# A change to a kernel

A Trainium2 kernel in Tile. Each change is traced through the code before it is run; then its result is given, and at the end why.

## The inputs

From the reference program:

~~~python
D_MODEL = 1024
BATCH = 1
SEQ = 1024
DEPTH = 1
HEAD_DIM = 64
A_Q_HEADS = 8
A_KV_HEADS = 2
A_WIDTH = A_Q_HEADS * HEAD_DIM
A_KV_WIDTH = A_KV_HEADS * HEAD_DIM
WINDOW = 128
BLOCK = 128
B_WIDTH = 256
B_BLOCKS = 4
B_BLOCK_DIM = B_WIDTH // B_BLOCKS
CONV_WIDTH = 4
LRU_C = 8.0
C_HEADS = 4
C_WIDTH = C_HEADS * HEAD_DIM
DECAY_RANK = 32
AICL_RANK = 32
VRES_RANK = 16
C_SHIFT_WIDTH = 3 * C_WIDTH + DECAY_RANK + AICL_RANK
GN_EPS = 64e-5
D_MIX = A_WIDTH + B_WIDTH + C_WIDTH
SPLIT_SIZES = (A_WIDTH, A_KV_WIDTH, A_KV_WIDTH, A_WIDTH,
               B_WIDTH, B_WIDTH,
               C_SHIFT_WIDTH, C_WIDTH)
D_IN = sum(SPLIT_SIZES)
LN_EPS = 1e-5
ALPHA = (2 * DEPTH) ** 0.25
BETA = (8 * DEPTH) ** -0.25
_first_inputs = first_inputs
_narrow_inputs = first_inputs
DEPTH_2 = 2
N_A = DEPTH_2 // 2
N_B = DEPTH_2 - N_A
N_META = 16
POOL_WINDOWS = (2, 4, 8, 16)
N_POOL_GROUPS = len(POOL_WINDOWS)
POOL_GROUP_DIM = D_MODEL // N_POOL_GROUPS
N_HEADS = 8
QK_NOPE_DIM = 128
def setup_inputs(seed=0):
    out = dict(first_inputs(seed))
    for name, value in second_inputs(seed + 1).items():
        if name != "x":
            out[name + "_2"] = value
    return out
def setup_inputs(seed=0):
    import zlib
    import numpy as np
    out = dict(_drawn_inputs(seed))
    spreads = {}
    factors = {'attn_sinks': 3.326,
     'meta_tokens_2': 3.48,
     'a_norm_2': 3.158,
     'a_scale_2': 3.119,
     'b_norm_2': 8.0,
     'b_q_norm_2': 8.0,
     'kv_norm_2': 8.0,
     'kv_lat_norm_2': 8.0,
     'router_g_bias_2': 22.047,
     'router_e_bias_2': 6.861}
    for name, (base, spread) in spreads.items():
        noise = np.random.default_rng([zlib.crc32(name.encode()), seed]).standard_normal(out[name].shape)
        drawn = base * np.exp(spread * noise) if base else spread * noise
        out[name] = __import__('jax').numpy.asarray(drawn.astype(out[name].dtype))
    for name, factor in factors.items():
        out[name] = (out[name] * factor).astype(out[name].dtype)
    return out
~~~

## The kernel

This version passes the check below. Parts that the changes do not touch are left out, as marked.

~~~python
import itertools
import numpy as np
from contextlib import ExitStack
import concourse.bacc as bacc
import concourse.bass as bass
import concourse.tile as tile
from concourse import mybir
from concourse._compat import with_exitstack
from concourse.bass_utils import run_bass_kernel_spmd
F32 = mybir.dt.float32
F32R = mybir.dt.float32r
BF16 = mybir.dt.bfloat16
I32 = mybir.dt.int32
AF = mybir.ActivationFunctionType
ALU = mybir.AluOpType
AX = mybir.AxisListType
PSUM = bass.MemoryType.PSUM
DRAM = bass.MemoryType.DRAM
D = 1024
S = 1024
NMETA = 16
L = S + NMETA
NT = 9
NE = 32
FE = 256
BIG = 1048576.0
EPS = 1e-6
def rows_of(i):
    return NMETA if i == 0 else 128
def tok0(i):
    return 0 if i == 0 else NMETA + 128 * (i - 1)
BASE_CONST = (("upper", 128), ("tok1", 4 * NT), ("valid", 2 * NT), ("iota", 128))
VECTORS = (("rwkv_w0", 2), ("rwkv_a0", 2), ("rwkv_kk", 2), ("rwkv_ka", 2), ("rwkv_gn_w", 2), ("rwkv_gn_b", 2), ("conv_b", 2),
# ... lines 34 to 74 left out
def moe_rows(lay):
    return (L, 0) if lay == 0 else (S, NMETA)
class Ctx:
    pass
def setup(K, ctx, cst):
    nc, tc = K.nc, K.tc
    K.const = ctx.enter_context(tc.tile_pool(name="const", bufs=1))
    K.small = K.moec = K.work = K.wring = None
    K.dram = ctx.enter_context(tc.tile_pool(name="dram", bufs=1, space=DRAM))
    K.ident = K.const.tile([128, 128], F32, name="ident")
    nc.scalar.dma_start(K.ident, cst["ident"])
    vec = K.const.tile([128, sum(n for _, n in VECTORS)], F32, name="vec")
# ... lines 87 to 93 left out
    base = K.const.tile([128, sum(n for _, n in BASE_CONST)], F32, name="base")
# ... lines 95 to 99 left out
    K.upper_b = K.const.tile([128, 128], BF16, name="upper_b")
    nc.vector.tensor_copy(K.upper_b, K.upper)
    K.ones_b = K.const.tile([128, 128], BF16, name="ones_b")
    nc.vector.memset(K.ones_b, 1.0)
    K.mhalf = K.const.tile([128, 1], F32, name="mhalf")
    nc.vector.memset(K.mhalf, -0.5)
    K.rank8 = K.const.tile([128, 8], F32, name="rank8")
    nc.vector.tensor_scalar(K.rank8, K.iota[:, 0:8], -1.0, 8.0, op0=ALU.mult, op1=ALU.add)
    K.rank4 = K.rank8[:, 4:8]
    K.hn_d = [K.dram.tile([moe_rows(l)[0], D], F32, name=f"hn_d{l}") for l in range(2)]
    K.y_d = [K.dram.tile([2 * moe_rows(l)[0], D], F32, name=f"y_d{l}") for l in range(2)]
CH = 32
NCH = S // CH
HC = 0.5 * float(np.exp(-0.5))
ALPHA = 2.0 ** 0.25
C_Q, C_K, C_V, C_GA, C_XB, C_GB, C_C, C_GC = 0, 512, 640, 768, 1280, 1536, 1792, 2624
FIRST_CONST = (("bones", 128), ("scanm", 256), ("maskg", 128), ("maskw", 256))
# ... lines 117 to 136 left out
def mm3(nc, out, l, r, start=True, stop=True):
    nc.tensor.matmul(out, lhsT=l[0], rhs=r[0], start=start, stop=False)
    nc.tensor.matmul(out, lhsT=l[0], rhs=r[1], start=False, stop=False)
    nc.tensor.matmul(out, lhsT=l[1], rhs=r[0], start=False, stop=stop)
def split(nc, src, hi, lo, scale=None):
    if scale is None:
        nc.scalar.activation(hi, src, AF.Copy)
    else:
        nc.scalar.activation(hi, src, AF.Copy, scale=scale)
    if scale is None:
        nc.vector.tensor_tensor(lo, src, hi.bitcast(F32), op=ALU.subtract)
    else:
        nc.vector.scalar_tensor_tensor(lo, src, scale, hi.bitcast(F32), op0=ALU.mult, op1=ALU.subtract)
GAPS = 1.0, 1.4, 0.5
URGENT = 0
SPLIT_FIRST = 100
class Weave:
    def __init__(w):
        w.t, w.streams, w.n = 0.0, [], 0
    def add(w, prio, gen, wait=0.0):
        w.n += 1
        w.streams.append([prio, w.n, w.t + wait, gen])
        w.streams.sort(key=lambda x: x[:2])
# ... lines 160 to 178 left out
class First:
    def __init__(f, K, cst):
# ... lines 181 to 186 left out
        t = c.tile([128, n], F32, name="cfirst")
# ... lines 188 to 193 left out
        hb = c.tile([128, 6, 2], F32, name="vhb")
# ... lines 195 to 197 left out
        sp = c.tile([128, 2, 2], F32, name="vsp")
# ... lines 199 to 205 left out
        f.e12 = c.tile([128, 1], F32, name="e12")
        nc.vector.memset(f.e12, 1e-12)
        d = K.dram
        f.d_in = d.tile([5, 256, S], F32, name="d_in")
        f.d_op = d.tile([5, 256, S], F32, name="d_op")
        f.d_n = d.tile([4, NCH, 32, 32], F32, name="d_n")
        f.d_z = d.tile([4, NCH, 32, 32], F32, name="d_z")
    def load_x(f):
# ... lines 214 to 217 left out
        for i in range(8):
            x = f.io.tile([128, D], F32, name="x_in", tag="x_in", bufs=4)
            nc.sync.dma_start(x, f.A["x"][0, i * 128:(i + 1) * 128, :])
            for a in range(2):
                tp = f.ps.tile([128, 4, 128], F32, name="tpx", tag=("tpp", "rg")[a])
# ... lines 223 to 229 left out
    def wload(f, cols):
        nc = f.nc
        raw = f.wp.tile([128, 8, 128], F32, name="wraw", tag="wraw", bufs=1)
        m = 0
        for c0, n in cols:
            nc.sync.dma_start(raw[:, :, m:m + n], f.A["w_in"][0][:, c0:c0 + n].rearrange("(j p) c -> p j c", p=128))
            m += n
        hi = f.wp.tile([128, 8, 128], F32R, name="whi", tag="whi", bufs=2)
        lo = f.wp.tile([128, 8, 128], F32R, name="wlo", tag="wlo", bufs=2)
        nc.scalar.activation(hi[:, :, :m], raw[:, :, :m], AF.Copy)
        f.lo_eng.tensor_tensor(lo[:, :, :m], raw[:, :, :m], hi[:, :, :m].bitcast(F32), op=ALU.subtract)
        return hi, lo, m
    def mtiles(f, items):
        nc = f.nc
        nxt = f.wload(items[0][0])
        for k, (cols, make, ready) in enumerate(items):
# ... lines 246 to 251 left out
            for h in range(2):
                while f.have_x < 4 * h + 4 or ready is not None and not ready(h):
                    yield None
                ps = f.ps.tile([128, 512], F32, name="pm", tag="acc", bufs=2)
# ... lines 256 to 263 left out
    def shifted(f, B, mucol, m, then):
        nc, v = f.nc, f.v
        cs = B.tile([128, S + 1], F32, name="cs", tag="cs", bufs=1)
        nc.gpsimd.memset(cs[:, 0:1], 0.0)
        def sink(h, ps):
            nc.scalar.activation(cs[:m, 1 + h * 512:513 + h * 512], ps, AF.Copy)
            if h:
                d = B.tile([128, S], F32, name="csd", tag="csd", bufs=1)
                nc.gpsimd.tensor_tensor(d[:m], cs[:m, 0:S], cs[:m, 1:S + 1], op=ALU.subtract)
                xs = B.tile([128, S], F32, name="xs", tag="xs", bufs=2)
                nc.vector.scalar_tensor_tensor(xs[:m], d[:m], v["mu"][:m, mucol:mucol + 1], cs[:m, 1:S + 1], op0=ALU.mult,
                                               op1=ALU.add)
                then(xs)
        return sink
    def c_items(f, B):
        nc = f.nc
        def low(wl):
            nc.scalar.activation(wl[0:32], wl[0:32], AF.Tanh)
            x3 = [B.tile([96, S], F32R, name=f"x3{i}", bufs=1) for i in range(2)]
            for i, x in enumerate(x3):
                r, o = slice(32 * i, 32 * i + 32), slice(32 - 32 * i, 64 - 32 * i)
                nc.scalar.activation(x[r], wl[r], AF.Copy)
                nc.vector.tensor_tensor(x[o], wl[r], x[r].bitcast(F32), op=ALU.subtract)
                nc.gpsimd.tensor_copy(x[64:96], wl[r])
            f.W.add(1, f.low_rank(B, x3), 12.0)
# ... lines 289 to 291 left out
                def put(xs, n=n, q=q):
                    nc.scalar.dma_start(f.d_in[n, q * 128:(q + 1) * 128, :], xs)
                items.append(([(C_C + c0 + q * 128, 128)], lambda q=q, m0=m0, put=put: f.shifted(B, m0 + q, 128, put), None))
        return items
    def low_rank(f, B, x3):
        nc, v = f.nc, f.v
        w3 = B.tile([96, 2, 256], F32R, name="w3", bufs=1)
        raw = B.tile([96, 2, 256], F32, name="w2", bufs=1)
# ... lines 300 to 303 left out
        for i in range(2):
            for q in range(2):
                o = B.tile([128, S], F32, name="wo", tag="xs", bufs=2)
                for h in range(2):
                    ps = f.ps.tile([128, 512], F32, name="pw", tag=("sc", "oo")[h])
# ... lines 309 to 318 left out
    def prep(f, P, u):
        nc, K, v = f.nc, f.K, f.v
        ts = slice(u * 256, (u + 1) * 256)
        W = [128, 2, 256]
        T = lambda n, b=1: P.tile(W, F32, name="p_" + n, tag="p_" + n, bufs=b)
        bc = lambda n: v[n][:, :, None].to_broadcast(W)
        dr = lambda d, i, j: d[i:j, :, ts].rearrange("n (q p) t -> p n q t", p=128)
        l3 = P.tile([128, 3, 2, 256], F32, name="l3", tag="l3", bufs=2)
        l2 = P.tile([128, 2, 2, 256], F32, name="l2", tag="l2", bufs=1)
# ... lines 328 to 336 left out
        sq = P.tile(W, F32, name="p_sq", tag="p_w", bufs=3)
        nc.scalar.activation(sq, kk, AF.Square)
        yield 0.0, 6.0
        ps = f.ps.tile([128, 512], F32, name="pk", tag="rs")
# ... lines 341 to 344 left out
        t = P.tile(W, F32, name="p_t", tag="p_w", bufs=3)
# ... lines 346 to 351 left out
        ps = f.ps.tile([128, 512], F32, name="pb", tag="rs")
# ... lines 353 to 359 left out
        e = P.tile(W, F32, name="p_e", tag="p_w", bufs=3)
# ... lines 361 to 364 left out
        e2 = P.tile(W, F32, name="p_e2", tag="p_w", bufs=3)
# ... lines 366 to 369 left out
        e3 = P.tile(W, F32, name="p_e3", tag="p_w", bufs=3)
# ... lines 371 to 376 left out
        pn = f.ps.tile([128, 8, 32], F32, name="pn", tag="rc")
# ... lines 378 to 384 left out
        n1 = P.tile([128, 8, 32], F32, name="n1", tag="n1", bufs=1)
# ... lines 386 to 390 left out
    def solve(f, P):
        nc = f.nc
        n = P.tile([128, 32, 32], F32, name="sv_n", tag="sv_n", bufs=1)
        nc.sync.dma_start(n, f.d_n.rearrange("g c s t -> (g c) s t"))
        x = P.tile([128, 32, 32], F32, name="sv_x", tag="sv_x", bufs=1)
        nc.gpsimd.memset(x, 0.0)
        nc.gpsimd.memset(x.rearrange("p j t -> p (j t)")[:, 0::33], 1.0)
        tmp = P.tile([128, 32, 32], F32, name="sv_t", tag="sv_t", bufs=1)
# ... lines 399 to 404 left out
    def chain_init(f, R):
        nc = f.nc
        f.bk = []
        for b in range(2):
            bk = R.tile([128, 4, 4, 2, 32], F32, name=f"bk{b}", bufs=1)
            ar = R.tile([128, 4, 2, 2, 2, 32], F32, name=f"ar{b}", bufs=1)
            zb = R.tile([128, 4, 4, 32], F32, name=f"zb{b}", bufs=1)
            for t in (bk, ar, zb):
                nc.gpsimd.memset(t, 0.0)
            f.bk.append((bk, ar, zb))
        f.S = R.tile([128, 2, 64], F32, name="S0", tag="S", bufs=3)
        nc.vector.memset(f.S, 0.0)
    def chain_load(f, R, g):
# ... lines 418 to 421 left out
        c2 = R.tile([128, 2, 2, 128], F32, name="c2", tag="c2", bufs=1)
        ars = R.tile([128, 2, 2, 128], F32, name="ars", tag="ars", bufs=2)
        bon = R.tile([128, 2, 128], F32, name="bon", tag="bon", bufs=2)
# ... lines 425 to 428 left out
        cv = R.tile([128, 2, 128], F32, name="cv", tag="cv", bufs=1)
# ... lines 430 to 441 left out
        yall = R.tile([128, 4, 64], F32, name="yall", tag="yall", bufs=2)
        return ars, bon, yall, cv
    def chain(f, R):
# ... lines 445 to 448 left out
        def local_a(i):
# ... lines 450 to 452 left out
            st = f.ps.tile([128, 512], F32, name="rs", tag="rs")
            tps = st[:, 0:256].rearrange("p (q k) -> p q k", q=2)
            if c == 0:
# ... lines 456 to 458 left out
                f.vt4 = R.tile([128, 2, 128], F32, name="vt4", tag="vt4", bufs=2)
# ... lines 460 to 462 left out
            X = R.tile([128, 2, 64], F32, name="X", tag="X", bufs=2)
# ... lines 464 to 467 left out
            bkt = R.tile([128, 2, 128], F32, name="bkt", tag="bkt", bufs=2)
            nc.scalar.activation(bkt, tps, AF.Copy)
            return X, bkt
        def local_b(i):
# ... lines 472 to 474 left out
            st = f.ps.tile([128, 512], F32, name="rg", tag="rg")
# ... lines 476 to 479 left out
            ge = R.tile([128, 2, 2, 2, 32], F32, name="ge", tag="ge", bufs=2)
# ... lines 481 to 488 left out
        for i in range(NCH):
# ... lines 490 to 495 left out
            SP = R.tile([128, 2, 64], F32, name="SP", tag="SP", bufs=2)
            with f.first():
                nc.gpsimd.tensor_tensor(SP, S0, f.pc[:, :, i][:, :, None].to_broadcast([128, 2, 64]), op=ALU.mult)
            e = f.ps.tile([128, 512], F32, name="re", tag="rg")[:, 0:64]
# ... lines 500 to 504 left out
            es = R.tile([128, 64], F32, name="es", tag="es", bufs=2)
# ... lines 506 to 514 left out
            d = f.ps.tile([128, 512], F32, name="rd", tag="rc")[:, 0:64]
# ... lines 516 to 525 left out
            s = f.ps.tile([128, 512], F32, name="rx", tag="rs")[:, 0:128].rearrange("p (q v) -> p q v", q=2)
            for q in range(2):
                nc.tensor.matmul(s[:, q, :], lhsT=bkt[:, q, :], rhs=X[:, q, :], start=True, stop=True)
            f.S = R.tile([128, 2, 64], F32, name="S1", tag="S", bufs=3)
# ... lines 530 to 534 left out
            yp = f.ps.tile([128, 512], F32, name="ry", tag="rc")[:, 0:64]
# ... lines 536 to 545 left out
    def chain_out(f, R, g, L):
# ... lines 547 to 549 left out
        W = [128, 4, 64]
        mean = R.tile([128, 4, 1], F32, name="gmean", tag="gmean", bufs=2)
# ... lines 552 to 554 left out
        sq = R.tile(W, F32, name="gsq", tag="yo", bufs=1)
        nc.gpsimd.tensor_tensor(sq, yall, yall, op=ALU.mult)
        var = R.tile([128, 4, 1], F32, name="gvar", tag="gvar", bufs=2)
# ... lines 558 to 562 left out
        yt = f.ps.tile([128, 2, 2, 2, 32], F32, name="yt", tag="tpp")
        for a in range(2):
            nc.tensor.transpose(yt[:, a].rearrange("p q h t -> p (q h t)"), yall[:, 2 * a:2 * a + 2].rearrange("p c v -> p (c v)"), K.ident)
        y = R.tile([128, 2, 2, 2, 32], F32, name="yo", tag="yo", bufs=1)
# ... lines 567 to 577 left out
    def gate(f, cols, m):
        nc = f.nc
        def sink(h, ps):
            t = f.wp.tile([128, 512], F32, name="st", tag="st", bufs=1)
            nc.scalar.activation(t, ps, AF.Tanh, scale=0.5)
            b4 = lambda a: a.rearrange("p (b t) -> p b t", b=4)
            nc.vector.scalar_tensor_tensor(f.y[:, 4 * h:4 * h + 4, m, :], b4(t), 1.0, b4(ps), op0=ALU.add, op1=ALU.mult)
            f.gated.add((m, h))
        return cols, lambda: sink, None
    def lru_item(f, P, q):
        nc = f.nc
        def make():
            xb = P.tile([128, S + 3], F32, name="xb", tag="xb", bufs=1)
            nc.gpsimd.memset(xb[:, 0:3], 0.0)
            def sink(h, ps):
                nc.scalar.activation(xb[:, 3 + h * 512:515 + h * 512], ps, AF.Copy)
                if h:
                    f.xb.append(xb)
            return sink
        return [(C_XB + q * 128, 128)], make, lambda h: f.conv == 2 * q
    def lru(f, P):
        nc, K, v = f.nc, f.K, f.v
        stt = nc.vector.scalar_tensor_tensor
        gw = P.tile([128, 2, 2, 128], F32, name="gw", bufs=1)
        nc.scalar.dma_start(gw, f.A["gw"])
        for q in range(2):
# ... lines 604 to 607 left out
            for h in range(2):
                t0 = h * 512
                T = lambda n, b=1: P.tile([128, 512], F32, name="u_" + n, tag="u_" + n, bufs=b)
# ... lines 611 to 618 left out
                for g in range(2):
                    ps = f.ps.tile([128, 512], F32, name="pg", tag=("sc", "oo")[g])
# ... lines 621 to 640 left out
    def kv_items(f, P):
        nc, K = f.nc, f.K
        f.kh = [P.tile([128, S], F32R, name=f"kh{g}", bufs=1) for g in range(2)]
        f.kl = [P.tile([128, S], F32R, name=f"kl{g}", bufs=1) for g in range(2)]
        f.vt = P.tile([128, 8, 128], F32, name="vtok", bufs=1)
        f.vch = []
        def ksink(h, ps):
            t = slice(h * 512, (h + 1) * 512)
            for g in range(2):
                r = slice(64 * g, 64 * g + 64)
                for o in range(2):
                    w = slice(64 * o, 64 * o + 64)
                    nc.scalar.activation(f.kh[g][w, t], ps[r], AF.Copy)
                    nc.vector.tensor_tensor(f.kl[g][w, t], ps[r], f.kh[g][w, t].bitcast(F32), op=ALU.subtract)
        def vsink(h, ps):
            t = f.wp.tile([128, 512], F32, name="vch", tag="st", bufs=1)
            nc.scalar.activation(t, ps, AF.Copy)
            f.W.add(2, f.v_by_token(h, t), 1.0)
        return [([(C_K, 128)], lambda: ksink, None), ([(C_V, 128)], lambda: vsink, None)]
    def v_by_token(f, h, t):
        nc = f.nc
        tp = f.ps.tile([128, 4, 128], F32, name="tpv", tag="tpp")
        for i in range(4):
            nc.tensor.transpose(tp[:, i, :], t[:, i * 128:(i + 1) * 128], f.K.ident)
        nc.scalar.activation(f.vt[:, 4 * h:4 * h + 4, :], tp, AF.Copy)
        yield 0.43, 0.0
    def q_item(f, m):
        nc = f.nc
        def make():
            def sink(h, ps):
                qT = [f.Q.tile([128, 512], F32R, name=n, tag=n, bufs=3) for n in ("qT0", "qT1")]
                for g in range(2):
                    r, o = slice(64 * g, 64 * g + 64), slice(64 - 64 * g, 128 - 64 * g)
                    nc.scalar.activation(qT[g][r], ps[r], AF.Copy, scale=0.125)
                    nc.vector.scalar_tensor_tensor(qT[g][o], ps[r], 0.125, qT[g][r].bitcast(F32), op0=ALU.mult,
                                                   op1=ALU.subtract)
                f.qT[2 * m + h] = qT
            return sink
        return ([(C_Q + m * 64, 64), (C_Q + 256 + m * 64, 64)], make,
                lambda h: f.scored >= 8 * (m - 1) + 4 * h)
    def swa(f, P):
        nc, K, v = f.nc, f.K, f.v
        W = f.W
        f.scored = 0
        s_of, at = {}, {}
        def scores(b):
# ... lines 687 to 689 left out
            sc = f.ps.tile([128, 2, 256], F32, name="sc", tag="sc")
            s = s_of[b] = P.tile([128, 2, 256], F32, name="s", tag="s", bufs=2)
            sm = P.tile([128, 5, 2], F32, name="sm", tag="sm", bufs=3)
# ... lines 693 to 712 left out
        def turn(b):
            m, n = divmod(b, 8)
            b0 = 1 if n == 0 else 0
            tp = f.ps.tile([128, 2, 2, 128], F32, name="tpp", tag="tpp")
            for g in range(2):
                for c in range(b0, 2):
                    nc.tensor.transpose(tp[:, g, c, :], s_of[b][:, g, c * 128:(c + 1) * 128], K.ident)
            pT = P.tile([128, 2, 2, 128], F32, name="pT", tag="pT", bufs=2)
            nc.scalar.activation(pT[:, :, b0:], tp[:, :, b0:], AF.Copy)
            return pT
        def values(b, pT):
            m, n = divmod(b, 8)
            b0 = 1 if n == 0 else 0
            if n % 2 == 0:
                f.oo = f.ps.tile([128, 2, 128], F32, name="oo", tag="oo")
# ... lines 728 to 753 left out
    def proj(f, tiles):
# ... lines 755 to 759 left out
        for j in range(8):
            tag = ("wraw", "whi", "wlo")[j % 3]
            raw = f.wp.tile([128, D], F32, name="woraw", tag=tag, bufs=1 if j % 3 == 0 else 2)
# ... lines 763 to 769 left out
        for i in range(tiles):
            while f.done <= i or f.ya <= i or not f.lru_done:
                yield None
            yield from f.out_tile(i, [f.wp.tile([128, 8, 128], F32R, name=n, tag=n, bufs=2) for n in ("whi", "wlo")],
                                  lambda: f.ps.tile([128, 512], F32, name="po", tag="acc", bufs=2))
# ... lines 775 to 789 left out
    def out_proj(f, P, started):
        nc, K, A = f.nc, f.K, f.A
        two = lambda: [P.tile([128, 8, 128], F32R, name=n, tag=n, bufs=2) for n in ("yhi", "ylo")]
        ys = two()
        g = P.tile([128, 2, D], F32, name="lng", bufs=1)
        nc.scalar.dma_start(g[:, 0, :], A["ln_g"][0][None, :].to_broadcast([128, D]))
        nc.scalar.dma_start(g[:, 1, :], A["ln_b"][0][None, :].to_broadcast([128, D]))
        for i in range(8):
            if i >= started:
                for n, _ in enumerate(f.out_tile(i, ys or two(), lambda: K.ps_a.tile([128, 512], F32, name="po", tag="acc"))):
# ... lines 800 to 805 left out
            st = P.tile([128, 2, 6], F32, name="bst", tag="bst", bufs=2)
            for c in range(2):
                nc.vector.bn_stats(st[:, c, :], x[:, c * 512:c * 512 + 512])
            mv = P.tile([128, 4], F32, name="mv", tag="mv", bufs=2)
# ... lines 810 to 815 left out
    def run(f, hold, ctx, started):
        nc, tc, K = f.nc, f.tc, f.K
        W = f.W = Weave()
# ... lines 819 to 823 left out
        with ExitStack() as st:
            pool = lambda n, side="left": tc.tile_pool(name=n, bufs=1, side=side, reuse_waits="tile")
            f.ps = st.enter_context(tc.tile_pool(name="ps1", bufs=1, space=PSUM, reuse_waits="tile"))
            f.arena = hold.enter_context(pool("arena")).tile([128, 16384], F32, name="arena", bufs=1)
            f.wp = st.enter_context(pool("wp"))
            f.y = ctx.enter_context(pool("hp", "right")).tile([128, 8, 8, 128], F32, name="yT", bufs=1)
            f.h = [None] + [f.y[:, i].rearrange("p m t -> p (m t)") for i in range(8)]
            f.pc = f.c.tile([128, 2, NCH], F32, name="pc", bufs=1)
# ... lines 832 to 843 left out
                        def prep():
                            for u in range(4):
                                yield from f.prep(P, u)
# ... lines 847 to 866 left out
def first_max(K, v, n, rank, out, tag):
    nc = K.nc
    m = K.small.tile([128, NT, 1], F32, name="fm", tag=tag + "m", bufs=1)
    nc.vector.tensor_reduce(m, v, AX.X, ALU.max)
    eq = K.small.tile([128, NT, n], F32, name="fe", tag=tag + "e", bufs=1)
    nc.vector.tensor_tensor(eq, v, m.to_broadcast([128, NT, n]), op=ALU.is_equal)
    nc.vector.tensor_tensor(eq, eq, rank[:, None, :].to_broadcast([128, NT, n]), op=ALU.mult)
    k = K.small.tile([128, NT, 1], F32, name="fk", tag=tag + "k", bufs=1)
    nc.vector.tensor_reduce(k, eq, AX.X, ALU.max)
    nc.vector.tensor_tensor(out, eq, k.to_broadcast([128, NT, n]), op=ALU.is_equal)
    return m
def moe_consts(K, lay, P):
    nc, A = K.nc, K.A
    wr = P.tile([128, 8, 36], F32, name="wr", bufs=1)
# ... lines 881 to 883 left out
    rb = P.tile([128, 36], F32, name="rb", bufs=1)
    nc.scalar.dma_start(rb[:, 0:4], A["router_g_bias_2"][lay][None, :].to_broadcast([128, 4]))
    nc.scalar.dma_start(rb[:, 4:36], A["router_e_bias_2"][lay][None, :].to_broadcast([128, 32]))
    g = P.tile([128, D], F32, name="fg", bufs=1)
    nc.scalar.dma_start(g, A["ffn_norm_2"][lay][None, :].to_broadcast([128, D]))
    lg = K.moec.tile([128, NT, 36], F32, name="lg", bufs=1)
    nc.vector.memset(lg[:, 0, :], 0.0)
    return wr, rb, g, lg
def moe_front(K, lay, P, i, x, C):
# ... lines 893 to 896 left out
    hT = P.tile([128, 8, 128], F32, name="hT", tag="hT", bufs=2)
    for a in range(2):
        tp = K.ps_f.tile([128, 4, 128], F32, name="tp", tag="f")
# ... lines 900 to 904 left out
    pl = K.ps_f.tile([128, 512], F32, name="pl", tag="f")
# ... lines 906 to 908 left out
    hn = P.tile([128, D], F32, name="hn", tag="hn", bufs=K.hbufs)
# ... lines 910 to 914 left out
def moe_route(K, lay, lg):
    nc = K.nc
    sm, mc = K.small, K.moec
    T = lambda n, sh, p=sm, dt=F32: p.tile([128] + sh, dt, name=n, bufs=1)
# ... lines 919 to 935 left out
    pp = K.ps_a.tile([128, 512], F32, name="pp", tag="acc")
# ... lines 937 to 940 left out
    pc = K.ps_a.tile([128, 512], F32, name="pc", tag="acc")
# ... lines 942 to 958 left out
    R = dict(pos=pos, rhs=rhs, cnt=cnti)
# ... lines 960 to 963 left out
    gate = R["gate"] = mc.tile([128, NT, 2], F32, name="gate")
# ... lines 965 to 973 left out
def slot_table(K, lay, R, pos, P):
    nc = K.nc
    ps = K.ps_a.tile([128, 512], F32, name="pst", tag="acc")
    for j in (1, 0):
        n = 32 * (2 + j)
        for i0, i1 in ((0, 5), (5, NT)):
            sh = [128, i1 - i0, 128]
            oh = K.small.tile([128, 5, 128], BF16, name="poh", tag="poh", bufs=2)
# ... lines 982 to 986 left out
    row, z = (K.small.tile([128, 32], F32, name=n, tag=n, bufs=1) for n in ("trow", "tz"))
    lo = K.small.tile([128, 32], F32, name="tlo", tag="tlo", bufs=1)
# ... lines 989 to 991 left out
    nc.vector.scalar_tensor_tensor(row, row, -1.0, z, op0=ALU.add, op1=ALU.add)
    tab = P.tile([128, 2, 32], I32, name="tab", bufs=1)
    nc.vector.tensor_copy(tab[:, 0], row)
    nc.vector.scalar_tensor_tensor(tab[:, 1], ps[:, 64:96], float(moe_rows(lay)[0]), row, op0=ALU.mult, op1=ALU.add)
    return tab
def load_unit(K, lay, e, k, t):
    nc, A = K.nc, K.A
    one = isinstance(e, int)
    w = lambda n: A[n][lay, e] if one else A[n][lay][bass.ds(e, 1)]
    if k < 2:
        t = t.rearrange("p (q j f) -> p q j f", q=2, j=4)
        for q, n in enumerate(("w_gate_2", "w_up_2")):
            r = w(n).rearrange("(p j) f -> p j f" if one else "o (p j) f -> p (o j) f", j=8)
            nc.sync.dma_start(t[:, q], r[:, 4 * k:4 * k + 4, :])
    else:
        t = t.rearrange("p (j d) -> p j d", j=2)
        nc.sync.dma_start(t, w("w_down_2").rearrange("(j p) d -> p j d" if one else "o (j p) d -> p (o j) d", j=2))
    return t
class Weights:
    def __init__(w, K, lay, P, n):
        w.K, w.lay, w.slots, w.units = K, lay, [], []
        w.extend(P, n)
    def extend(w, P, n):
        w.slots = [(P, f"wu{k}") for k in range(n)] + w.slots
    def tile(w):
        w.slots.append(w.slots.pop(0))
        return w.slots[-1][0].tile([128, 2048], F32, name="wu", tag=w.slots[-1][1], bufs=1)
    def feed(w, n=1):
        for _ in range(n):
            u = len(w.units)
            if u < 3 * NE:
                w.units.append(load_unit(w.K, w.lay, u // 3, u % 3, w.tile()))
def halves(K, src):
    r = []
    for n in ("whi", "wlo"):
        t = K.work.tile([128, 1024], F32R, name=n, tag=n, bufs=4)
        r.append(t.rearrange("p (a b c) -> p a b c", a=src.shape[1], b=src.shape[2]))
    split(K.nc, src, r[0], r[1])
    return r
def gather(K, lay, src, xg):
    K.nc.gpsimd.indirect_dma_start(out=xg, out_offset=None, in_=K.hn_d[lay],
                                   in_offset=bass.IndirectOffsetOnAxis(ap=src, axis=0),
                                   bounds_check=moe_rows(lay)[0] - 1, oob_is_err=False)
    return xg
def expert(K, lay, get, done, xg, dst, y_d):
    nc = K.nc
    xT = [K.work.tile([128, 8, 128], F32R, name=n, tag=n, bufs=2) for n in ("xThi", "xTlo")]
    for a in range(2):
        tp = K.ps_t.tile([128, 4, 128], F32, name="tp", tag="tp")
        for j in range(4):
            nc.tensor.transpose(tp[:, j, :], xg[:, (4 * a + j) * 128:(4 * a + j + 1) * 128], K.ident)
        split(nc, tp, xT[0][:, 4 * a:4 * a + 4, :], xT[1][:, 4 * a:4 * a + 4, :])
    pg = K.ps_m.tile([128, 2, FE], F32, name="pg", tag="pg")
    for b in range(4):
        if b % 2 == 0:
            gu = get(b // 2)
        hi, lo = halves(K, gu[:, :, 2 * (b % 2):2 * (b % 2) + 2, :])
        if b % 2:
            done()
        for i in range(2):
            j = 2 * b + i
            mm3(nc, pg, (xT[0][:, j, :], xT[1][:, j, :]), (hi[:, :, i, :], lo[:, :, i, :]), start=j == 0, stop=j == 7)
    sg = K.work.tile([128, FE], F32, name="sg", tag="sg", bufs=1)
    nc.scalar.activation(sg, pg[:, 0, :], AF.Silu)
    hh = K.work.tile([128, FE], F32, name="hh", tag="hh", bufs=2)
    nc.vector.tensor_tensor(hh, sg, pg[:, 1, :], op=ALU.mult)
    th = K.ps_a.tile([128, 4, 128], F32, name="th", tag="acc")
    for j in range(2):
        nc.tensor.transpose(th[:, j, :], hh[:, j * 128:(j + 1) * 128], K.ident)
    hT = [K.work.tile([128, 2, 128], F32R, name=n, tag=n, bufs=2) for n in ("hhhi", "hhlo")]
    split(nc, th[:, 0:2, :], hT[0], hT[1])
    y = K.work.tile([128, D], F32, name="ye", tag="ye", bufs=2)
    py = K.ps_m.tile([128, 2, 512], F32, name="py", tag="py", bufs=1)
    wd = get(2)
    for j in range(2):
        hi, lo = halves(K, wd[:, j:j + 1, :].rearrange("p o (q d) -> p o q d", q=2))
        for q in range(2):
            mm3(nc, py[:, q], (hT[0][:, j, :], hT[1][:, j, :]), (hi[:, 0, q, :], lo[:, 0, q, :]), start=j == 0, stop=j == 1)
    done()
    nc.scalar.activation(y, py.rearrange("p q d -> p (q d)"), AF.Copy)
    st = nc.gpsimd.indirect_dma_start(out=y_d, out_offset=bass.IndirectOffsetOnAxis(ap=dst, axis=0),
                                      in_=y, in_offset=None, bounds_check=2 * moe_rows(lay)[0] - 1, oob_is_err=False)
    for o in K.scat:
        K.tc.declare_no_dep(st.ins, o.ins, reason="other rows")
    K.scat.append(st)
RING = 11
MORE_AT = 30
def moe_experts(K, lay, lg, w):
    nc, tc = K.nc, K.tc
    pool = K.pool
    y_d = K.y_d[lay]
    with pool("mtab") as K.tabs:
        K.xg = []
        for b in range(2):
            t = K.tabs.tile([128, D], F32, name=f"xg{b}", bufs=1)
            nc.gpsimd.memset(t, 0.0)
            K.xg.append(t)
        with pool("mrt") as K.small:
            R = moe_route(K, lay, lg)
            tab = R["tab"]
        with pool("mexp") as K.work, tc.tile_pool(name="ps_m", bufs=2, space=PSUM, reuse_waits="tile") as K.ps_m:
            K.scat = []
            xg = [gather(K, lay, tab[:, 0, e:e + 1], K.xg[e]) for e in range(2)]
            for e in range(NE):
                if e == MORE_AT:
                    moe_more(K, lay, R, y_d, w)
                    K.scat = []
                expert(K, lay, lambda k: w.units[3 * e + k], w.feed, xg[e], tab[:, 1, e:e + 1], y_d)
                if e + 2 < NE:
                    xg.append(gather(K, lay, tab[:, 0, e + 2:e + 3], K.xg[e % 2]))
    return R["gate"]
def moe_add(K, lay, P, h, gate):
    nc = K.nc
    y_d = K.y_d[lay]
    n = moe_rows(lay)
    yv = y_d.rearrange("(j t) d -> t j d", j=2)
    ys = {}
    def load(i):
        r, t0 = rows_of(i), tok0(i) - n[1]
        ys[i] = P.tile([128, 2, D], F32, name="yc", tag="yc", bufs=K.ybufs)
        nc.sync.dma_start(ys[i][:r], yv[t0:t0 + r])
    for i in range(lay, min(NT, lay + K.ybufs)):
        load(i)
    for i in range(lay, NT):
        r = rows_of(i)
        y = ys.pop(i)
        for j in range(2):
            nc.vector.scalar_tensor_tensor(h[i][:r], y[:r, j], gate[:r, i, j:j + 1], h[i][:r], op0=ALU.mult, op1=ALU.add)
        if i + K.ybufs < NT:
            load(i + K.ybufs)
        yield i
def moe_more(K, lay, R, y_d, w):
    nc, tc = K.nc, K.tc
    n = nc.values_load(R["cnt"][0:1, 0:1], min_val=0, max_val=L)
    wo, xg = w.tile(), w.tile()[:, :D]
    with tc.If(n > 128):
        nblk = (n + 127) // 128
        with K.pool("mov") as K.small:
            pos = K.small.tile([128, 2, NT], F32, name="pos2", bufs=1)
            nc.vector.tensor_copy(pos, R["pos"])
            with tc.For_i(1, nblk, 1) as b:
                nc.vector.tensor_scalar(pos, pos, -128.0, None, op0=ALU.add)
                tab = slot_table(K, lay, R, pos, K.small)
                with tc.For_i(0, NE, 1) as e:
                    K.scat = []
                    get = lambda k: load_unit(K, lay, e, k, wo)
                    nc.gpsimd.memset(xg, 0.0)
                    sd = K.small.tile([128, 2], I32, name="sd", bufs=1)
                    nc.vector.tensor_copy(sd[:, 0:1], tab[:, 0, bass.ds(e, 1)])
                    nc.vector.tensor_copy(sd[:, 1:2], tab[:, 1, bass.ds(e, 1)])
                    expert(K, lay, get, lambda: None, gather(K, lay, sd[:, 0:1], xg), sd[:, 1:2], y_d)
WIN = (2, 4, 8, 16)
ASCALE = float((128 + 64) ** -0.5)
def second_constants():
    f = np.float32
    p = np.arange(128)
    c = {}
    band = np.zeros((128, 4, 128), f)
    halo = np.zeros((128, 4, 16), f)
    band0 = np.zeros((16, 4, 16), f)
    halo0 = np.zeros((16, 4, 16), f)
    for g, w in enumerate(WIN):
        d = p[None, :] - p[:, None]
        band[:, g] = ((d >= 0) & (d < w)) / f(w) - (d == 0)
        d = p[None, :16] + 128 - p[:, None]
        halo[:, g] = (d < w) / f(w)
        halo0[:, g] = halo[112:, g]
        t = np.arange(16)
        d = t[None, :] - t[:, None]
        band0[:, g] = ((d >= 0) & (d < w)) / np.minimum(t + 1, w)[None, :].astype(f) - (d == 0)
    c["band"] = np.concatenate([band, halo], 2)
    z = np.zeros((16, 4, 32), f)
# ... lines 1164 to 1179 left out
def rstd(K, P, src, rows, n, tag):
    nc = K.nc
    junk = P.tile([128, n], BF16, name="jk", tag="jk" + tag, bufs=1)
    ss = P.tile([128, 3], F32, name="ss", tag="ss" + tag, bufs=3)
    nc.scalar.activation(junk[:rows], src, AF.Square, accum_out=ss[:rows, 0:1])
    nc.vector.tensor_scalar(ss[:rows, 1:2], ss[:rows, 0:1], 1.0 / n, EPS, op0=ALU.mult, op1=ALU.add)
    nc.gpsimd.tensor_tensor(ss[:rows, 2:3], ss[:rows, 1:2], K.mhalf[:rows], op=ALU.pow)
    return ss[:rows, 2:3]
def bcast_row(K, P, src, name, n=D):
    t = P.tile([128, n], F32, name=name, bufs=1)
    K.nc.scalar.dma_start(t, src[None, :].to_broadcast([128, n]))
    return t
def load_const(K, P, cst, names):
    o = {}
    for n in names:
        t = P.tile(list(cst[n].shape), F32, name="c" + n, bufs=1)
        K.nc.scalar.dma_start(t, cst[n])
        o[n] = t
    return o
def pool_mixer(K, P, cst, h):
    nc, A = K.nc, K.A
    C = load_const(K, P, cst, ("band", "band0"))
    last = None
    hna = lambda n: P.tile([128, D], F32, name=n, tag="hna", bufs=3)
    sc = hna("asc")
    nc.scalar.dma_start(sc, A["a_scale_2"][0][None, :].to_broadcast([128, D]))
    w = [P.tile([128, 4, 2, 256], F32R, name=n, bufs=1) for n in ("awhi", "awlo")]
# ... lines 1207 to 1215 left out
    for i in range(NT):
# ... lines 1217 to 1220 left out
        pp = [P.tile([128, 8, 128], F32R, name=n, tag=n, bufs=2) for n in ("pphi", "pplo")]
        halo = P.tile([128, 8, 16], F32, name="halo", tag="halo", bufs=2)
        band = C["band0"] if i == 0 else C["band"]
        for j0, j1 in ((0, 3), (3, 6), (6, 8)):
            n = j1 - j0
            ps = K.ps_t.tile([128, 3, 144], F32, name="pb", tag="tp")
# ... lines 1227 to 1234 left out
        for a in range(2):
            ps = K.ps_p.tile([128, 512], F32, name="pa", tag="pa")
# ... lines 1237 to 1244 left out
class Mla:
    def __init__(m, K, cst):
        m.K, m.cst = K, cst
        m.nc, m.A = K.nc, K.A
        m.oT_d = K.dram.tile([8, 128, S], F32, name="oT_d")
        m.h_d = K.dram.tile([S, D], F32, name="h_d")
        v = m.v = K.vec
        m.nc.vector.tensor_scalar(v["b_q_norm_2"], v["b_q_norm_2"], ASCALE, None, op0=ALU.mult)
    def outputs(m, P):
        m.ckT = [P.tile([128, 2, L], F32R, name=n, bufs=1) for n in ("ckhi", "cklo")]
        m.cqT = [P.tile([128, 3, S], F32R, name=n, bufs=1) for n in ("cqhi", "cqlo")]
        m.kr1 = P.tile([128, L], F32R, name="kr1", bufs=1)
        m.krl = P.tile([128, L], F32R, name="krl", bufs=1)
    def gained(m, P, src, k, n, gain, name, bufs=1):
        nc = m.nc
        raw = P.tile([128, k, n], F32, name=name + "r", tag=f"raw{k * n}", bufs=bufs)
        src = src if type(src) is list else [src]
        for a, x in enumerate(src):
            nc.sync.dma_start(raw[:, :, a * n // len(src):(a + 1) * n // len(src)], x)
        w = [P.tile([128, k, n], F32R, name=name + x, tag=name + x, bufs=bufs) for x in ("hi", "lo")]
        for j in range(k):
            split(nc, raw[:, j], w[0][:, j], w[1][:, j], scale=gain[:, j:j + 1])
        return w
    def rope_op(m, P, ps, r, i, nh, out, tag):
        nc = m.nc
        c = m.rope[:r, i, 0][:, None, :].to_broadcast([r, nh, 64])
        u = P.tile([128, nh, 64], F32, name="ru", tag="ru" + tag, bufs=1)
        w = P.tile([128, nh, 64], F32, name="rw", tag="rw" + tag, bufs=1)
        nc.vector.tensor_tensor(u[:r], ps, c, op=ALU.mult)
        for a in range(2):
            s = m.rope[:r, i, 1, 32 * a:32 * a + 32][:, None, :].to_broadcast([r, nh, 32])
            nc.vector.tensor_tensor(w[:r, :, 32 * a:32 * a + 32], ps[:, :, 32 - 32 * a:64 - 32 * a], s, op=ALU.mult)
        sh = [r, nh, 2, 64]
        nc.vector.tensor_tensor(out, u[:r][:, :, None, :].to_broadcast(sh), w[:r][:, :, None, :].to_broadcast(sh), op=ALU.add)
    def front_raw(m, ring):
        m.raw = []
        for src, c in ((m.A["w_dkv_2"], 320), (m.A["b_w_dq_2"][0], 384)):
            for a in range(2):
                raw = ring.tile()[:, :4 * c].rearrange("p (j c) -> p j c", j=4)
                m.nc.sync.dma_start(raw, src[a * 512:(a + 1) * 512].rearrange("(j p) c -> p j c", p=128))
                m.raw.append(raw)
    def front_weights(m, P):
        nc, K, A, v = m.nc, m.K, m.A, m.v
        m.wf = []
        for k, c, gain in ((0, 320, v["kv_norm_2"]), (2, 384, v["b_norm_2"])):
            hi, lo = (P.tile([128, 8, c], F32R, name=f"wf{n}{c}", bufs=1) for n in ("hi", "lo"))
            for a in range(2):
                raw = m.raw[k + a]
                for j in range(4 * a, 4 * a + 4):
                    split(nc, raw[:, j - 4 * a], hi[:, j], lo[:, j], scale=gain[:, j:j + 1])
            m.wf.append((hi, lo))
    def front(m, P, h, tiles):
# ... lines 1297 to 1300 left out
        for i in tiles:
# ... lines 1302 to 1308 left out
            hT = [P.tile([128, 8, 128], F32R, name=n, tag=n, bufs=2) for n in ("hThi", "hTlo")]
            for a in range(2):
                tp = K.ps_t.tile([128, 4, 128], F32, name="tph", tag="tp")
# ... lines 1312 to 1314 left out
            c = K.ps_a.tile([128, 512], F32, name="pc", tag="acc")
# ... lines 1316 to 1319 left out
            if i:
                cq = K.ps_f.tile([128, 512], F32, name="pq", tag="q")
# ... lines 1322 to 1328 left out
    def latents(m, P, i, c, cq):
# ... lines 1330 to 1333 left out
        cn = P.tile([128, 256], F32, name="cn", tag="cn", bufs=2)
        nc.vector.tensor_scalar(cn[:r], c[:r, :256], rk, None, op0=ALU.mult)
        kr = P.tile([128, 1, 2, 64], F32, name="kr", tag="kr", bufs=2)
        m.rope_op(P, c[:r, 256:320].rearrange("p (h d) -> p h d", h=1), r, i, 1, kr[:r], "k")
        tp = K.ps_f.tile([128, 4, 128], F32, name="tpc", tag="t")
# ... lines 1339 to 1347 left out
        qn = P.tile([128, 384], F32, name="qn", tag="qn", bufs=2)
        nc.vector.tensor_scalar(qn, cq[:, :384], rq, None, op0=ALU.mult)
        tp = K.ps_f.tile([128, 4, 128], F32, name="tpq", tag="t")
# ... lines 1351 to 1354 left out
    def k_proj(m, P, hd):
        nc, K = m.nc, m.K
        w = m.gained(P, m.A["w_uk_2"].rearrange("(j p) h d -> p j h d", p=128)[:, :, hd, :], 2, 128, m.v["kv_lat_norm_2"], "uk")
        kn = [P.tile([128, L], F32R, name=n, tag=n, bufs=2) for n in ("knhi", "knlo")]
        for k0, k1 in ((0, 348), (348, 694), (694, 1040)):
            ps = K.ps_a.tile([128, 512], F32, name="pkn", tag="acc")
            for j in range(2):
                mm3(nc, ps[:, :k1 - k0], (w[0][:, j], w[1][:, j]), (m.ckT[0][:, j, k0:k1], m.ckT[1][:, j, k0:k1]),
                    start=j == 0, stop=j == 1)
            split(nc, ps[:, :k1 - k0], kn[0][:, k0:k1], kn[1][:, k0:k1])
        return kn
    def q_weights(m, P, heads, cols, tag):
        src = m.A["b_w_uq_2"][0].rearrange("(j p) h d -> p j h d", p=128)
        return m.gained(P, [src[:, :, hd, cols] for hd in heads], 3, 128, m.v["b_q_norm_2"], tag)
    def q_proj(m, P, w):
        nc, K = m.nc, m.K
        qn = [P.tile([128, S], F32R, name=n, tag=n, bufs=2) for n in ("qnhi", "qnlo")]
        for a in range(2):
            ts = slice(a * 512, (a + 1) * 512)
            ps = K.ps_a.tile([128, 512], F32, name="pqn", tag="acc")
            for j in range(3):
                mm3(nc, ps, (w[0][:, j, 0:128], w[1][:, j, 0:128]), (m.cqT[0][:, j, ts], m.cqT[1][:, j, ts]),
                    start=j == 0, stop=j == 2)
            split(nc, ps, qn[0][:, ts], qn[1][:, ts])
        return qn
    def r_proj(m, P, w, half, qr=None):
        nc, K = m.nc, m.K
        qr = qr or [P.tile([128, S], F32R, name="qr", tag="qr", bufs=3) for _ in range(2)]
        for a in half:
            ts = slice(a * 512, (a + 1) * 512)
            ps = K.ps_a.tile([128, 512], F32, name="pqr", tag="acc")
            for j in range(3):
                mm3(nc, ps, (w[0][:, j], w[1][:, j]), (m.cqT[0][:, j, ts], m.cqT[1][:, j, ts]), start=j == 0, stop=j == 2)
            t = [P.tile([128, 512], F32, name="rt", tag=f"rt{b}", bufs=1) for b in range(2)]
# ... lines 1389 to 1398 left out
    def v_proj(m, P, pr, tiles, part=None):
        nc, K = m.nc, m.K
        if part is None:
# ... lines 1402 to 1404 left out
            part = [P.tile([128, NT, 256], F32R, name=n, tag=n, bufs=2) for n in ("vhi", "vlo")], w
        vt, w = part
        for i in tiles:
            r = rows_of(i)
            ts = slice(tok0(i), tok0(i) + r)
            ps = K.ps_a.tile([128, 512], F32, name="pv", tag="acc")
# ... lines 1411 to 1415 left out
    def attention(m, P):
        nc, K, A, v = m.nc, m.K, m.A, m.v
        mk = P.tile([128, 128], BF16, name="mkb", bufs=1)
        nc.gpsimd.dma_start(mk, m.cst["maskc"])
        idb = P.tile([128, 128], BF16, name="idb", bufs=1)
        nc.vector.tensor_copy(idb, K.ident)
        m.ropeq = P.tile([128, 2, S], F32, name="ropeq", bufs=1)
# ... lines 1423 to 1430 left out
        for hd in range(8):
            for p in range(4):
                pT = [P.tile([128, NT, 256], F32R, name=n, tag=n, bufs=2) for n in ("pThi", "pTlo")]
# ... lines 1434 to 1455 left out
    def values(m, P, hd, p, vt, pT):
        nc, K = m.nc, m.K
        po = K.ps_a.tile([128, 512], F32, name="po", tag="acc")
# ... lines 1459 to 1466 left out
        o = P.tile([128, 256], F32, name="oT", tag="oT", bufs=3)
        nc.scalar.activation(o, po[:, :256], AF.Copy)
        nc.sync.dma_start(m.oT_d[hd, :, p * 256:(p + 1) * 256], o)
    def softmax(m, P, i, qn, qr, kn, mk, idb, pT, q0):
# ... lines 1471 to 1479 left out
        sc = K.ps_s.tile([128, 2, 512], F32, name="sc", tag="sc")
        parts = [sc[:, a, :w] for a, w in enumerate(ch[:2])]
        if i == 8:
            sx = K.ps_a.tile([128, 512], F32, name="sx", tag="acc")
# ... lines 1484 to 1494 left out
        s = P.tile([128, 8], F32, name="ms", tag="ms", bufs=3)
        pw = P.tile([128, L], F32, name="pw", tag="pw", bufs=2)
# ... lines 1497 to 1509 left out
        for j0 in range(0, i + 1, 4):
            j1 = min(j0 + 4, i + 1)
            tp = K.ps_t.tile([128, 4, 128], F32, name="tpP", tag="tp")
# ... lines 1513 to 1515 left out
    def out_proj(m, P, h, then, ring):
        nc, K, A = m.nc, m.K, m.A
        w = [[P.tile([128, D], F32R, name=f"wo{n}{j}", bufs=1) for n in ("hi", "lo")] for j in range(8)]
        for b in range(4):
            raw = ring.tile().rearrange("p (j d) -> p j d", j=2)
# ... lines 1521 to 1524 left out
        for b in range(4):
            y = ring.tile().rearrange("p (j t) -> p j t", j=8)
# ... lines 1527 to 1531 left out
        for i in range(8):
            y = [P.tile([128, 8, 128], F32R, name=n, tag=n, bufs=2) for n in ("oyhi", "oylo")]
# ... lines 1534 to 1537 left out
            for c in range(2):
                cs = slice(c * 512, c * 512 + 512)
                ps = K.ps_a.tile([128, 512], F32, name="po2", tag="acc")
# ... lines 1541 to 1544 left out
def final_norm(K, P, h, out, tiles):
    nc = K.nc
    g = bcast_row(K, P, K.A["final_norm_2"], "fin")
    for i in tiles:
        rs = rstd(K, P, h[i], 128, D, "n")
        o = P.tile([128, D], F32, name="fo", tag="fo", bufs=3)
        nc.vector.scalar_tensor_tensor(o, h[i], rs, g, op0=ALU.mult, op1=ALU.mult)
        nc.sync.dma_start(out[0, (i - 1) * 128:i * 128, :], o)
LAG = 3
STARTED = 2
FEED = 1
def second(K, m, cst, f, hold, hctx, out):
    tc, nc = K.tc, K.nc
    pool = K.pool = lambda n, side="left": tc.tile_pool(name=n, bufs=1, side=side, reuse_waits="tile")
    psum = lambda n, b: tc.tile_pool(name=n, bufs=b, space=PSUM, reuse_waits="tile")
    h = f.h
    h[0] = hctx.enter_context(pool("h0", "right")).tile([128, D], F32, name="h0", bufs=1)
# ... lines 1562 to 1567 left out
    with pool("mc0", "right") as K.moec:
        with pool("pm", "right") as P, psum("ps_f", 2) as K.ps_f, psum("ps_p", 2) as K.ps_p:
            C = moe_consts(K, 0, P)
# ... lines 1571 to 1574 left out
                def step(i, fill):
                    for _ in range(2):
                        for s in (fill, mix if i < NT else None, fronts[i - 1] if i else None):
                            if s is not None:
                                next(s)
# ... lines 1580 to 1585 left out
            hold.close()
            w = Weights(K, 0, rctx.enter_context(pool("wr0")), RING)
            for i in range(8 - LAG, NT + 1):
                w.feed(FEED)
                step(i, None)
            w.feed(RING - FEED * (LAG + 2))
        gate = moe_experts(K, 0, C[3], w)
        m.front_raw(w)
        with pool("fw", "right") as P:
            m.front_weights(P)
            rctx.close()
            O = octx.enter_context(pool("mo"))
# ... lines 1598 to 1604 left out
    with pool("hp2", "right") as H, pool("mc1", "right") as K.moec:
        h = [None] + [H.tile([128, D], F32, name=f"hh{i}", bufs=1) for i in range(1, NT)]
        with pool("wr1") as R:
            w = Weights(K, 1, R, 9)
            K.hbufs = 1
            with pool("mfr", "right") as F, psum("ps_f", 3) as K.ps_f:
                C = moe_consts(K, 1, F)
                with pool("mw") as P:
                    m.out_proj(P, h, lambda i: [None for _ in moe_front(K, 1, F, i, h[i], C)], w)
            with pool("wx") as R:
                w.extend(R, RING - 9)
                w.feed(RING - 9)
                gate = moe_experts(K, 1, C[3], w)
        K.ybufs = 8
# ... lines 1619 to 1621 left out
def tile_model(ctx, tc, A, cst, out):
    K = Ctx()
# ... lines 1624 to 1629 left out
    K.c1 = hold.enter_context(tc.tile_pool(name="c1", bufs=1))
# ... lines 1631 to 1634 left out
_INS = ["x", "w_in", "w_out", "ln_g", "ln_b", "meta_tokens_2", "a_w_2", "a_scale_2", "b_w_dq_2", "b_w_uq_2",
        "b_w_o_2", "w_dkv_2", "w_uk_2", "w_uv_2", "ffn_norm_2", "router_g_2", "router_g_bias_2", "router_e_2",
        "router_e_bias_2", "w_gate_2", "w_up_2", "w_down_2", "final_norm_2"]
def kernel(**inputs):
# ... lines 1639 to 1642 left out
    for name, a in given.items():
        arrays[f"in_{name}"] = a
        A[name] = nc.dram_tensor(f"in_{name}", a.shape, mybir.dt.from_np(a.dtype), kind="ExternalInput").ap()
# ... lines 1646 to 1648 left out
    for name, a in cst.items():
        arrays[f"c_{name}"] = a
        C[name] = nc.dram_tensor(f"c_{name}", a.shape, F32, kind="ExternalInput").ap()
    out = nc.dram_tensor("out", (1, S, D), F32, kind="ExternalOutput").ap()
# ... lines 1653 to 1657 left out
~~~

## The check

Each version is built for the chip and then run in the instruction-level simulator with its race detector on. The run must end, and the outputs must be finite and agree with the reference within bounds. A version can fail by a data race, a semaphore race, a deadlock, NaN or inf, wrong values, a read of memory that it has not written, or a refusal by the build. The simulator fills memory that was never written with NaN and refuses most reads of bytes that still belong to an earlier tile. Tile gives a tile its slot at its first write; tiles of one tag take their slots in the order in which the code first writes them, while other ready work may be reordered; a deadlock over slots is found when the kernel is built.

## Change 1, to the kernel above

~~~diff
--- before.py
+++ after.py
@@ -1075,7 +1075,7 @@
         K.tc.declare_no_dep(st.ins, o.ins, reason="other rows")
     K.scat.append(st)
 RING = 11
-MORE_AT = 30
+MORE_AT = 28
 def moe_experts(K, lay, lg, w):
     nc, tc = K.nc, K.tc
     pool = K.pool
~~~

### Trace

1. The diff has one hunk: `MORE_AT` goes from 30 to 28. It moves the trip at which `if e == MORE_AT:` calls `moe_more` inside `for e in range(NE)`. Touched by this: the weight ring tags `wu0`..`wu10` (through `wo, xg = w.tile(), w.tile()[:, :D]`), the order of the `K.work` tags, the `K.scat` list, and the order of scatters into `y_d`. No shape, bank or pool size changes.

2. Space and legality. No tile is added and no size grows. The instructions are the same ones, at another place in the order. `moe_more` still runs inside the `mexp` and `ps_m` pools. This closes.

3. The ring at entry to layer 0's experts. `Weights(K, 0, ..., RING)` makes 11 slots of bufs=1 tags. `for i in range(8 - LAG, NT + 1)` is 5..9, five trips of `w.feed(1)`. Then `w.feed(RING - FEED * (LAG + 2))` feeds 11 - 5 = 6. So units 0..10 are loaded, one per slot, and the next `w.tile()` returns unit 0's slot.

4. One expert. `get(0)`, `get(1)` and `get(2)` read units 3e, 3e+1 and 3e+2. `done()` is `w.feed`, called at b=1, at b=3 and after the down projection: three feeds. Each comes after the unit whose slot it takes has been read: at e=0, b=1, unit 11 takes unit 0's slot after unit 0's second half has gone through `halves`. So at the start of trip e the count fed is min(96, 11 + 3e) and the count read is 3e.

5. Which slots does `moe_more` take? At the old e=30, 101 is capped to 96 fed and 90 read; units 90..95 are live. The next two slots last held units 85 and 86, both read in expert 28. The two borrowed slots were free.

6. The new e=28: 11 + 84 = 95 fed, 84 read. Units 84..94 are live: eleven units in eleven slots. The next `w.tile()` is the slot of unit 84 and the one after it is unit 85's. Thus `wo` is a new tile on unit 84's tag and `xg` one on unit 85's, each with bufs=1.

7. When are units 84 and 85 read? By `expert(K, lay, lambda k: w.units[3 * e + k], ...)` at e=28, after `moe_more`. `halves(K, gu...)` at b=0,1 reads unit 84 and at b=2,3 reads unit 85. `w.units` still names the old tiles, so their release depends on those readers.

8. Can the new tiles get their slots? The first write of `xg` is `nc.gpsimd.memset(xg, 0.0)` inside the two `For_i` loops inside `tc.If(n > 128)`. It needs unit 85 released. The first write of `wo` is the `dma_start` in `load_unit`, and needs unit 84 released. Both releases need expert 28's reads.

9. Could expert 28's reads simply be scheduled ahead of the `If` block? They write `whi` and `wlo` of `K.work` (bufs=4) through `split`. `moe_more`'s own `expert` writes tiles of the same tags earlier in the code, and tiles of one tag are first written in code order. So expert 28's `halves` cannot write before the block's `halves` have. The block's content is scheduled as a unit, and its `halves` read `wo`, which waits for unit 84. The cycle is closed: `wo` waits for unit 84's readers, those wait for the block's `whi` tiles, and those need `wo`.

10. Does the runtime value of `n` matter? No: the block is traced and given slots whether or not any expert overflows 128 rows, so the cycle is there at build.

11. Remaining places. `K.scat = []` after `moe_more` leaves experts 28..31 ordered behind the block's scatters, as experts 30 and 31 were; fewer pairs are exempted only across the cut. `K.xg[0]` and `K.xg[1]` already hold gathers for experts 28 and 29, and `moe_more` uses its own `xg`, so they are not disturbed. Unit 95's load in expert 28 would take unit 86's slot, called at b=1 before `get(2)` reads unit 86: a further early taking, which by itself only delays that DMA.

12. Layer 1. The ring also totals 11 (9 plus `extend` by 2); some feeds lie in unseen lines of `out_proj`, so nothing is claimed there. Layer 0 is met first.

13. Weighing. The certain fault is the borrowing of two ring slots still owned by units 84 and 85, whose only readers come later in the code and behind shared tags. It does not depend on timing. A stale read is not expected, because the slot is withheld rather than overwritten. The forecast is a deadlock over slots, found when the kernel is built.

Verdict before the run: it deadlocks (chance of passing: 3 in 100).

### Result

The version deadlocked.

~~~text
DeadlockException: Deadlock detected!
Tile wu_9869 (needed by I-9870, InstDMACopy from kernel.py::1008) is waiting for a slot of tag 'wu9' of pool 'wr0' (bufs=1); all of that tag's slots are held by wu_9343.
Tile wu_10225 (needed by I-10226, InstDMACopy from kernel.py::1284) is waiting for a slot of tag 'wu10' of pool 'wr0' (bufs=1); all of that tag's slots are held by wu_9365.
Tile wu_10227 (needed by I-10228, InstDMACopy from kernel.py::1284) is waiting for a slot of tag 'wu0' of pool 'wr0' (bufs=1); all of that tag's slots are held by wu_9407.
Tile wu_10229 (needed by I-10230, InstDMACopy from kernel.py::1284) is waiting for a slot of tag 'wu1' of pool 'wr0' (bufs=1); all of that tag's slots are held by wu_9448.
Tile wu_10231 (needed by I-10232, InstDMACopy from kernel.py::1284) is waiting for a slot of tag 'wu2' of pool 'wr0' (bufs=1); all of that tag's slots are held by wu_9470.
Tile wu_9642 (needed by I-9643, BassTileConditionalBlock from kernel.py::1127) is waiting for a slot of tag 'wu8' of pool 'wr0' (bufs=1); all of that tag's slots are held by wu_9302.
If the tiles on a line above must be live at the same time, raise bufs= for their tag or give some of them another tag.
  line 1653, in kernel: with tile.TileContext(nc) as tc:
~~~

## Trying a fix

Steps 6 to 9 found it: `BassTileConditionalBlock` from line 1127 needs `wu_9642`, the borrowed `xg`, on `wu8` (85 mod 11), which unit 85 holds as `wu_9302`. The later `wu9`, `wu10`, `wu0`, `wu1` and `wu2` lines queue behind. Holding back two feeds before the borrowing supplies two read-out slots.

~~~diff
--- before.py
+++ after.py
@@ -1097,5 +1097,6 @@
                     moe_more(K, lay, R, y_d, w)
                     K.scat = []
-                expert(K, lay, lambda k: w.units[3 * e + k], w.feed, xg[e], tab[:, 1, e:e + 1], y_d)
+                feed = lambda: w.feed(int(e >= MORE_AT or len(w.units) < 3 * MORE_AT + RING - 2))
+                expert(K, lay, lambda k: w.units[3 * e + k], feed, xg[e], tab[:, 1, e:e + 1], y_d)
                 if e + 2 < NE:
                     xg.append(gather(K, lay, tab[:, 0, e + 2:e + 3], K.xg[e % 2]))
~~~

Trip 28 now starts with 93 units fed and 84 read, so nine are live. The borrowed slots are `wu5` and `wu6`, last read for units 82 and 83 in expert 27. Expert 28's three feeds load units 93 to 95, each after the read of its slot's old unit. Space is unchanged. Layer 1 likely enters with 11 fed too, and the cap bounds it anyway. The remaining risk is a fault in the moved block that the deadlock hid. Chance of passing: 90 in 100.

The patched version passed the check.

The pass confirms that two held-back feeds cure the fault with trip 28 kept; the patched version was not run on a chip. It gives up loading units 93 and 94 ahead in expert 27. The forecast's count for layer 1 rests partly on left-out feeds of `out_proj`, but the same bound covers that layer. A pass does not show which slots were borrowed. Another place to mend is `moe_more`, with tiles of its own if space allows.

## Why change 1 failed

The deciding rule, from the message and the tile rules, is that the slot of a bufs=1 tag stays held until its tile's last reader is done, so a borrower written before that reader cannot wait for it when the reader is itself held behind the borrower. Before the change, trip 30 protected these lines: the borrowed slots were those of units 85 and 86, both read in expert 28.

On a chip. The build stops while the instructions are being ordered, so no program exists and nothing reaches a chip.

The trace in hindsight. Steps 6 to 9 decided it. The message lists no line for 'wu7', so unit 84's part in step 8 is unconfirmed, and step 9's path through `whi` and `wlo` is an inference that the message does not show. Step 11's early load of unit 95 appears in the message as a further wait; in the patched version that load comes in expert 28 after unit 86 has been read. Step 12 left layer 1 open, because some of its feeds lie in left-out lines; the pass covers both layers.

To carry over. When a change moves code that borrows tiles from a prefetch ring, count the units loaded and the units read at the new trip, and check that each borrowed slot's last reader stands earlier in the code than the borrower, or else that nothing holds that reader behind the borrower.
